# A change to a kernel

A Trainium2 kernel in Tile. Each change is traced through the code before it is run; then its result is given, and at the end why.

## The inputs

From the reference program:

~~~python
D_MODEL = 1024
BATCH = 1
SEQ = 256
DEPTH = 4
N_MIXERS = 4
HEAD_DIM = 64
RMS_EPS = 1e-6
NEG_INF = -1e30
TINY = 1e-30
Q_BLOCK = 128
A_HEADS = D_MODEL // HEAD_DIM
A_KV_HEADS = A_HEADS // 4
A_GROUP = A_HEADS // A_KV_HEADS
A_CMP_BLOCK = 32
A_CMP_STRIDE = 16
A_CMP_HIDDEN = 4 * HEAD_DIM
A_SEL_BLOCK = 64
A_SEL_TOPK = 16
A_WINDOW = 512
A_Q_BLOCK = 64
A_FORCE_BONUS = 1e3
A_SPLITS = (A_HEADS * HEAD_DIM,) + (A_KV_HEADS * HEAD_DIM,) * 6 + (3 * A_HEADS, D_MODEL)
A_IN = sum(A_SPLITS)
B_HEADS = D_MODEL // (2 * HEAD_DIM)
B_IN = 4 * D_MODEL
C_PATTERNS = ((128, 1), (512, 4), (2048, 16))
C_GROUPS = 3
C_HEADS = 4
C_V_DIM = D_MODEL // C_HEADS
C_Q_BLOCK = 64
C_IN = 2 * C_GROUPS * C_HEADS * HEAD_DIM + 2 * D_MODEL
D_HEADS = D_MODEL // HEAD_DIM
D_IN = 4 * D_MODEL
DEPTH_2 = 1
GRID_W = 64
NA_HEADS = 8
NA_HEAD_DIM = 64
NA_WIN_ROWS_MAX = 8
NA_WIN_COLS = 16
NA_WIDTH = NA_HEADS * NA_HEAD_DIM
MLA_HEADS = 8
MLA_Q_RANK = 256
MLA_KV_RANK = 128
MLA_NOPE_DIM = 64
def setup_inputs(seed=0):
    out = dict(first_inputs(seed))
    for name, value in second_inputs(seed + 1).items():
        if name != "x":
            out[name + "_2"] = value
    return out
def setup_inputs(seed=0):
    import zlib
    import numpy as np
    out = dict(_drawn_inputs(seed))
    spreads = {}
    factors = {'a_cmp_pos_k': 3.764,
     'b_lambda': 3.749,
     'b_sub_gain': 3.378,
     'b_ada_2': 4.562,
     'g_norm1_2': 8.0,
     'w_in_2': 3.036,
     'g_na_q_2': 8.0,
     'g_na_k_2': 8.0,
     'na_rpb_2': 8.0,
     'g_q_lat_2': 8.0,
     'w_uq_2': 8.0,
     'g_kv_lat_2': 8.0,
     'w_ukv_2': 4.933,
     'g_mla_q_2': 8.0,
     'g_mla_k_2': 8.0,
     'w_proj_na_2': 4.07,
     'w_proj_mla_2': 4.943,
     'w_out_2': 3.256,
     'g_norm2_2': 32.714,
     'e_bias_2': 12.843}
    for name, (base, spread) in spreads.items():
        noise = np.random.default_rng([zlib.crc32(name.encode()), seed]).standard_normal(out[name].shape)
        drawn = base * np.exp(spread * noise) if base else spread * noise
        out[name] = jnp.asarray(drawn.astype(out[name].dtype))
    for name, factor in factors.items():
        out[name] = (out[name] * factor).astype(out[name].dtype)
    return out
~~~

## The kernel

This version passes the check below. Parts that the changes do not touch are left out, as marked.

~~~python
import math
from contextlib import ExitStack
import numpy as np
import concourse.bass as bass
import concourse.tile as tile
from concourse import mybir
from concourse._compat import with_exitstack
F32 = mybir.dt.float32
F32R = mybir.dt.float32r
I32 = mybir.dt.int32
BF16 = mybir.dt.bfloat16
AF = mybir.ActivationFunctionType
# ... lines 13 to 15 left out
P = 128
S = 256
D = 1024
# ... lines 19 to 158 left out
    big = np.float32(BIG)
# ... lines 160 to 188 left out
class Kernel:
    NHL = 3
    NRAW = 3
    NB, NS = 34, 66
    def __init__(self, ctx, tc, ins, out, stop=None):
# ... lines 194 to 198 left out
        self.wp = ctx.enter_context(tc.tile_pool(name="wp", bufs=1, reuse_waits="tile"))
# ... lines 200 to 212 left out
    def copy(self, out, in_, eng=None):
        if eng is None:
            self.flip ^= 1
            eng = "av"[self.flip]
# ... lines 217 to 220 left out
    def split(self, hi, lo, src):
        self.cut = self.nc.scalar.activation(hi, src, AF.Copy)
        self.nc.vector.tensor_tensor(lo, src, hi.bitcast(F32), OP.subtract)
# ... lines 224 to 241 left out
    def stream_init(self):
# ... lines 243 to 249 left out
        self.raw, self.hl = {}, {}
        self.CH = 2048
    def stream_dma(self):
# ... lines 253 to 258 left out
        src = self.ins["w_all"][self.offs[i]:self.offs[i] + P * n].rearrange("(p n) -> p n", p=P)
        for c in (slice(0, n // 2), slice(n // 2, n)) if i == 0 else (slice(0, n),):
            self.nc.sync.dma_start(t[:, c], src[:, c])
        self.raw[i] = t
        self.n_dma += 1
    def stream_split(self):
# ... lines 265 to 275 left out
        else:
# ... lines 277 to 284 left out
            self.hl[i] = (v(hi), v(lo))
        self.stream_dma()
    lo_pool = True
    def get(self, name, ahead=True):
# ... lines 289 to 292 left out
        while (i not in self.hl or (ahead and len(self.hl) < self.NHL - 1)) and self.n_split < len(CHUNKS):
            self.stream_split()
        self.n_get += 1
        return self.hl.pop(i)
# ... lines 297 to 318 left out
    def proj_t(self, name, x, evac, nct=2):
        hi, lo = self.get(name)
        nk = hi.shape[1]
        for c0 in range(0, hi.shape[2] // P, 2):
            a = self.acc()
            av = a.rearrange("p (i t) -> p i t", i=2)
            for i in range(2):
                c = slice((c0 + i) * P, (c0 + i + 1) * P)
                for k in range(nk):
                    for j, (w, u) in enumerate(((hi, 0), (hi, 1), (lo, 0))):
                        self.nc.tensor.matmul(av[:, i, :], w[:, k, c], x[u][:, k, :],
# ... lines 330 to 332 left out
            evac(c0, av)
    def proj_n(self, names, x, evac):
        a, k0 = [], 0
        for nn, name in enumerate(names):
            hi, lo = self.get(name)
            nk, n = hi.shape[1], hi.shape[2]
            for tt in range(2):
                if nn == 0:
                    a.append(self.acc())
                for k in range(nk):
                    for j, (w, u) in enumerate(((hi, 0), (hi, 1), (lo, 0))):
# ... lines 344 to 350 left out
    def proj_rows(self, names, evacs):
        w = [self.get(n, ahead=False) for n in names]
        for tt in range(2):
            for (hi, lo), evac in zip(w, evacs):
                a = self.acc()
                n = hi.shape[2]
                for k in range(KT):
                    for j, (ww, u) in enumerate(((hi, 0), (hi, 1), (lo, 0))):
# ... lines 359 to 423 left out
    def transpose_u(self, tt, u):
        for j in range(2):
# ... lines 426 to 429 left out
            self.split(d(self.x[0]), d(self.x[1]), b.rearrange("p (k t) -> p k t", k=4))
    def out_proj(self, gt, evac):
        w = [self.get("out", ahead=False) for _ in range(4)]
        for tt in range(2):
            for hf in range(2):
                a = self.acc()
                for i in range(2):
                    hi, lo = w[2 * hf + i]
                    for k in range(4):
                        for j, (ww, u) in enumerate(((hi, 0), (hi, 1), (lo, 0))):
                            self.nc.tensor.matmul(a, gt[u][:, 4 * i + k, tt * P:(tt + 1) * P], ww[:, k, :],
                                                  start=(i == 0 and k == 0 and j == 0), stop=(i == 1 and k == 3 and j == 2))
                evac(tt, hf, a)
    def post_norm(self, layer):
# ... lines 444 to 448 left out
        def evac(tt, hf, a):
            if hf == 0:
                st[tt] = self.rowp.tile([P, D], F32, tag="scr", name="scr", bufs=3), self.row_sums()
            y, ss = st[tt]
            c = slice(512 * hf, 512 * hf + 512)
            sq = self.rowp.tile([P, 512], BF16, tag="sq", name="sq", bufs=1)
            self.square(sq, a, ss, hf)
            nc.vector.tensor_tensor(y[:, c], a, gp[:, c], OP.mult)
            if hf == 0:
# ... lines 458 to 464 left out
    def late_pools(self):
# ... lines 466 to 468 left out
        self.ap_ = self.ap_scope.enter_context(self.tc.tile_pool(name="ap", bufs=1, reuse_waits="tile"))
# ... lines 470 to 475 left out
    def neg_bias(self, src, slope, n=S):
        b = self.ap_.tile([P, S], F32, tag="nb", name="nb", bufs=2)
        self.nc.gpsimd.tensor_scalar(b[:, :n], src, slope, 0.0, op0=OP.mult, op1=OP.add)
# ... lines 479 to 537 left out
    def layer_a(self):
# ... lines 539 to 547 left out
        cp = ctx.enter_context(self.tc.tile_pool(name="cmp", bufs=1, reuse_waits="tile"))
        w2 = cp.tile([P, 2, 2, 64], F32, name="w2")
        nc.scalar.dma_start(w2[:, 0], self.ins["w2k"].rearrange("p (k c) -> p k c", k=2))
        nc.scalar.dma_start(w2[:, 1], self.ins["w2v"].rearrange("p (k c) -> p k c", k=2))
        hid = cp.tile([64, 2, 256], F32, name="hid")
        def compress(i, nm, pos):
            xt = cp.tile([P, 4, S], F32, tag="xt", name="xt")
            def evac(c0, a):
                for ct in range(2):
                    for b in range(2):
                        h = 2 * ct + b
                        src = a[b * 64:(b + 1) * 64, ct, :]
                        nc.scalar.activation(xt[0:64, h, :], src, AF.Copy)
                        nc.vector.tensor_copy(xt[64:128, h, 0:S - 1], src[:, 1:S])
            self.drain(self.proj_t(nm, self.x, evac))
            blk = cp.tile([P, 16, 60], F32, tag="blk", name="blk")
            for h in range(4):
                s0 = xt[:, h, :]
                src = bass.AP(tensor=s0.tensor, offset=s0.offset, ap=[s0.ap[0], [2, 16], [16, 15]])
                nc.vector.tensor_tensor(blk[:, :, h * 15:(h + 1) * 15], src,
                                        pos[:, :, None].to_broadcast([P, 16, 15]), OP.add)
            both = cp.tile([P, 16, P], F32R, tag="both", name="both", bufs=2)
            nc.gpsimd.memset(both.bitcast(F32), 0.0)
            self.split(both[:, :, 0:60], both[:, :, 64:124], blk)
            return both
        def hidden(i, nm, both):
            a = self.acc()
            for half in range(2):
                hi, lo = self.get(nm)
                for k in range(8):
                    for w in (hi, lo):
                        nc.tensor.matmul(a[:, :256], both[:, half * 8 + k, :], w[:, k, :],
                                         start=(half == 0 and k == 0 and w is hi), stop=(half == 1 and k == 7 and w is lo))
            t = cp.tile([64, 256], F32, tag="ht", name="ht")
# ... lines 582 to 586 left out
        def evac_k(br):
            def f(c0, a):
                for ct in range(2):
                    for b in range(2):
                        g = 2 * ct + b
                        src = a[b * 64:(b + 1) * 64, ct, :]
                        for o in range(2):
                            self.split(kcat[o * 64:(o + 1) * 64, 0, g, br, :], kcat[o * 64:(o + 1) * 64, 1, g, br, :], src)
# ... lines 595 to 606 left out
        def evac_q(g):
            def f(c0, a):
                for ct in range(2):
                    for b in range(2):
                        hh = 2 * ct + b
                        t = self.ap_.tile([P, S], F32R, tag=f"q{hh}", name=f"q{hh}", bufs=2)
                        src = a[b * 64:(b + 1) * 64, ct, :]
                        nc.scalar.activation(t[0:64], src, AF.Copy, scale=-0.125)
                        nc.vector.scalar_tensor_tensor(t[64:128], src, -0.125, t[0:64].bitcast(F32),
# ... lines 616 to 620 left out
        for k in range(KT):
            for j, (w, u) in enumerate(((hi, 0), (hi, 1), (lo, 0))):
                nc.tensor.matmul(a[:48, :S], w[:, k, :], self.x[u][:, k, :], start=(k == 0 and j == 0), stop=(k == KT - 1 and j == 2))
        gl = cp.tile([48, S], F32, name="gl")
# ... lines 625 to 629 left out
        for tt in range(2):
# ... lines 631 to 633 left out
        ge = cp.tile([64, 2, 256], F32, name="ge")
# ... lines 635 to 643 left out
        hT = cp.tile([P, 2, 2, 64], F32, name="hT")
# ... lines 645 to 649 left out
        src = a[:64, 0:60].rearrange("p (g n) -> p g n", g=4)
        for o in range(2):
            self.split(kcc[o * 64:(o + 1) * 64, 0, :, 0:15], kcc[o * 64:(o + 1) * 64, 1, :, 0:15], src)
# ... lines 653 to 692 left out
        def s2(u):
# ... lines 694 to 705 left out
            pt = self.ap_.tile([P, 2, 2, 4, P], F32, tag="pt", name="pt", bufs=1)
            pct = self.ap_.tile([16, 4, P], F32, tag="pct", name="pct", bufs=1)
            for br in range(2):
                for kt in range(qt + 1):
# ... lines 710 to 712 left out
                    self.copy(pt[:, br, kt], b.rearrange("p (h q) -> p h q", h=4))
# ... lines 714 to 717 left out
            st[u] = (pt, pct)
        def s3(u):
            g, qt = u
            pt, pct = st.pop(u)
            o = self.bank("o", 1)
            nc.tensor.matmul(o[:64], vc[:, g, :], pct[:15], start=True, stop=False)
            for br in range(2):
                for kt in range(qt + 1):
                    nc.tensor.matmul(o[:64], vn[:, kt, br, g * 64:(g + 1) * 64], pt[:, br, kt], start=False,
# ... lines 727 to 734 left out
            self.split(gt[0][:, 2 * g:2 * g + 2, qs], gt[1][:, 2 * g:2 * g + 2, qs], gf)
# ... lines 736 to 743 left out
    def layer_b(self):
# ... lines 745 to 786 left out
        def s2(h):
# ... lines 788 to 798 left out
            pt = self.ap_.tile([P, 3, P], F32, tag="pt", name="pt", bufs=2)
            self.copy(pt, b[:, :384].rearrange("p (k q) -> p k q", q=P))
            st[h] = pt
        def s3(h):
            pt = st.pop(h)
            o = self.bank("o", 1)
            hs = slice(h * P, (h + 1) * P)
            nc.tensor.matmul(o[:, :P], pt[:, 0], vn[:, 0, hs], start=True, stop=True)
            nc.tensor.matmul(o[:, P:S], pt[:, 1], vn[:, 0, hs], start=True, stop=False)
            nc.tensor.matmul(o[:, P:S], pt[:, 2], vn[:, 1, hs], start=False, stop=True)
# ... lines 809 to 817 left out
        def s4(h):
# ... lines 819 to 821 left out
            self.split(gt[0][:, h, :], gt[1][:, h, :], b[:, :S])
# ... lines 823 to 828 left out
    def layer_c(self):
# ... lines 830 to 859 left out
        def s2(h):
# ... lines 861 to 878 left out
            pt = self.ap_.tile([P, 384], F32, tag="pt", name="pt", bufs=3)
            self.copy(pt, b[:, :384])
            st[h] = pt
        def s3(h):
            pt = st.pop(h)
            o = self.bank("o", 1)
            ov = o.rearrange("p (j q) -> p j q", j=2)
            for j in range(2):
                c = slice(h * 256 + j * P, h * 256 + (j + 1) * P)
                nc.tensor.matmul(ov[:, j, :], vn[:, 0, c], pt[:, 0:S], start=True, stop=False)
                nc.tensor.matmul(ov[:, j, P:], vn[:, 1, c], pt[:, S:], start=False, stop=True)
            gf = self.ap_.tile([P, 2, S], F32, tag="gf", name="gf", bufs=2)
            nc.vector.scalar_tensor_tensor(gf, ov, 0.5, zs[:, 2 * h:2 * h + 2, :], op0=OP.mult, op1=OP.mult)
            self.split(gt[0][:, 2 * h:2 * h + 2, :], gt[1][:, 2 * h:2 * h + 2, :], gf)
# ... lines 893 to 897 left out
    def layer_d(self):
# ... lines 899 to 948 left out
        def s3(h):
# ... lines 950 to 957 left out
            if h % 2:
# ... lines 959 to 961 left out
                self.split(gt[0][:, j, :], gt[1][:, j, :], gf)
# ... lines 963 to 997 left out
    def mod_norm(self, gain, i):
# ... lines 999 to 1002 left out
        def norm(tt):
# ... lines 1004 to 1007 left out
            for j in range(2):
# ... lines 1009 to 1020 left out
                self.split(d(self.x[0]), d(self.x[1]), f)
# ... lines 1022 to 1043 left out
    def block_2(self):
# ... lines 1045 to 1050 left out
        self.ap_ = scope.enter_context(self.tc.tile_pool(name="nap", bufs=1, reuse_waits="tile"))
# ... lines 1052 to 1066 left out
        def evac_qk(i, dst, gain):
            t = self.ap_.tile([P, 2, 4, 64], F32, tag="qn", name="qn", bufs=3)
            def f(tt, a):
                self.copy(t[:, tt], a.rearrange("p (h d) -> p h d", h=4), "av"[tt])
# ... lines 1071 to 1095 left out
        def n2(h):
# ... lines 1097 to 1100 left out
            pt = self.ap_.tile([P, 2, S], F32, tag="pt", name="pt", bufs=2)
# ... lines 1102 to 1105 left out
            self.copy(pt, b.rearrange("p (k q) -> p k q", k=2))
            st[h] = pt
        def pv(v, dst):
            def f(h):
                pt = st.pop(h)
# ... lines 1111 to 1114 left out
                for kt in range(2):
                    nc.tensor.matmul(o[r, :S], v(h, kt), pt[:, kt], start=(kt == 0), stop=(kt == 1))
                if h % 2:
                    self.split(dst[0][:, h // 2, :], dst[1][:, h // 2, :], o[:, :S])
# ... lines 1119 to 1129 left out
        self.ap_ = lat_scope.enter_context(self.tc.tile_pool(name="latp", bufs=1, reuse_waits="tile"))
# ... lines 1131 to 1135 left out
        def evac_lat(tt, a):
# ... lines 1137 to 1144 left out
            for u in range(2):
# ... lines 1146 to 1152 left out
                for j, g in enumerate((self.gql[:, 0:1], self.gql[:, 1:2], self.gkvl)):
                    nc.vector.tensor_scalar(f[:, j], b[:, j * P:(j + 1) * P], g, None, op0=OP.mult)
                ts = slice(u * P, (u + 1) * P)
                self.split(qlT[0][:, :, ts], qlT[1][:, :, ts], f[:, 0:2])
                self.split(klT[0][:, :, ts], klT[1][:, :, ts], f[:, 2:3])
# ... lines 1158 to 1165 left out
        def evac_uq(i):
            t = self.ap_.tile([P, 2, 4, 96], F32, tag="mn", name="mn", bufs=2)
            def f(tt, a):
                self.copy(t[:, tt], a.rearrange("p (h d) -> p h d", h=4), "av"[tt])
# ... lines 1170 to 1175 left out
        def evac_ukv(i):
            t = self.ap_.tile([P, 2, 4, 96], F32, tag="mn", name="mn", bufs=2)
            def f(tt, a):
                av = a.rearrange("p (h d) -> p h d", h=4)
                nc.vector.tensor_copy(t[:, tt, :, 0:64], av[:, :, 0:64])
                nc.scalar.activation(vm[:, tt, 256 * i:256 * i + 256].rearrange("p (h d) -> p h d", h=4), av[:, :, 64:128], AF.Copy)
# ... lines 1182 to 1212 left out
        self.ap_ = mlap.enter_context(self.tc.tile_pool(name="mlap", bufs=1, reuse_waits="tile"))
# ... lines 1214 to 1220 left out
        def evac_pmla(i):
            def f(c0, a):
# ... lines 1223 to 1226 left out
                self.split(gt[0][:, c:c + 2, :], gt[1][:, c:c + 2, :], t)
# ... lines 1228 to 1237 left out
        def evac_y(tt, hf, a):
            c = slice(512 * hf, 512 * hf + 512)
# ... lines 1240 to 1242 left out
            if hf:
# ... lines 1244 to 1247 left out
    def route(self, sc, sel):
        nc, lp = self.nc, self.rp
        top = lp.tile([P, 2, 8, 8], F32, name="top")
        for tt in range(2):
# ... lines 1252 to 1260 left out
        for tt in range(2):
            nc.vector.max(g8[:, tt], gs[:, tt])
        nc.vector.memset(g8[:, :, 4:8], -mk)
        for tt in range(2):
# ... lines 1265 to 1271 left out
        for tt in range(2):
            nc.vector.max(t8[:, tt], sel[:, tt])
        for tt in range(2):
# ... lines 1275 to 1280 left out
        for tt in range(2):
            nc.tensor.matmul(b[:, 2 * P:3 * P], ob, m[:, tt, :], start=(tt == 0), stop=(tt == 1))
        for tt in range(2):
# ... lines 1284 to 1289 left out
        for c, src, shift in ((cnt, b[:, 2 * P:3 * P], self.crow), (cc, b[:, 3 * P:3 * P + 1], self.ccol)):
            nc.vector.tensor_tensor(c, src, shift, OP.subtract)
# ... lines 1292 to 1294 left out
        for i, lim in enumerate((0.0, 64.0)):
            nc.vector.tensor_scalar(junk, cnt, lim, 0.0, op0=OP.is_gt, op1=OP.add, accum_out=numf[:, i:i + 1])
        nc.vector.tensor_tensor(numf[:, 2:3], numf[:, 0:1], numf[:, 1:2], OP.subtract)
        num = self.mp.tile([1, 2], I32, name="num")
# ... lines 1299 to 1310 left out
        self.eid = self.mp.tile([1, n], I32, name="eid")
# ... lines 1312 to 1321 left out
        for tt in range(2):
            nc.vector.tensor_scalar(gt[:, tt].rearrange("p (c e) -> p c e", c=2), em[:, tt, None, :].to_broadcast([P, 2, E]),
                                    s[:, tt:tt + 1], 2.5, op0=OP.mult, op1=OP.mult)
        self.place = self.mp.tile([P, 2, n], F32, name="place")
        self.gsp = self.mp.tile([P, 2, n, 4], F32R, name="gsp")
        ti = lp.tile([P, 2], I32, name="token")
        nc.gpsimd.iota(ti, pattern=[[P, 2]], base=0, channel_multiplier=1)
# ... lines 1329 to 1331 left out
        for i, src in enumerate((pl, gt)):
            b = self.bank("t", 2)
            for tt in range(2):
                nc.tensor.transpose(b[:, tt * P:(tt + 1) * P], src[:, tt], self.ident)
# ... lines 1336 to 1342 left out
            else:
                self.split(self.gsp[:, :, :, 0], self.gsp[:, :, :, 1], bv)
# ... lines 1345 to 1367 left out
                nc.vector.scalar_tensor_tensor(u[:, c], self.h[:, tt, c], r, g[:, c], op0=OP.mult, op1=OP.mult)
                nc.vector.tensor_tensor(u[:, c], u[:, c], sh[:, c], OP.add)
            self.transpose_u(tt, u)
            self.us.append(u)
        return norm
    def moe(self):
        nc, tc = self.nc, self.tc
        self.mp = self.scope.enter_context(tc.tile_pool(name="mp", bufs=1, reuse_waits="tile"))
        self.g2row = self.mp.tile([P, D], F32, name="gate2")
        nc.scalar.dma_start(self.g2row, self.mrow[3:4, :].to_broadcast([P, D]))
        hn = [self.mp.tile([P, 2, D], F32R, name=f"hn{i}") for i in range(2)]
        route_scope = ExitStack()
        self.rp = route_scope.enter_context(tc.tile_pool(name="rp", bufs=1, reuse_waits="tile"))
        before, self.erow, self.ecol, self.crow, self.ccol, self.crow9, self.slot, self.enum = \
            self.take(self.rp, "consts_r", P, P, 1, P, 1, P, self.NB + self.NS, 1)
        self.iota, self.iota2 = self.take(self.mp, "consts_e", P, P)
        self.tri_b = self.rp.tile([P, P], BF16, name="tri_b")
        self.ones_b = self.rp.tile([P, P], BF16, name="ones_b")
        nc.gpsimd.tensor_copy(self.tri_b, before)
        nc.gpsimd.memset(self.ones_b, 1.0)
        y = [[self.bank("s", 3), self.bank("s", 3)], [self.bank("s", 3), self.bank("o", 1)]]
        us = self.us
        self.onehots = [self.mp.tile([P, 2, 4, P], F32R, name=f"ps{i}") for i in range(3)]
        eb = self.rp.tile([P, E], F32, name="eb")
        nc.gpsimd.dma_start(eb, self.ins["small"][384:448].rearrange("(o n) -> o n", o=1).to_broadcast([P, E]))
        sc = self.rp.tile([P, 2, E], F32, name="scores")
        sel = self.rp.tile([P, 2, E], F32, name="sel")
        sa = self.rp.tile([P, 2, S], F32, name="sa")
        at = [self.rp.tile([P, 2, S], F32R, name=f"sat{i}") for i in range(2)]
        def evac_router(tt, a):
            nc.scalar.activation(sc[:, tt], a, AF.Tanh, scale=0.5)
            nc.vector.tensor_scalar(sc[:, tt], sc[:, tt], 0.5, 0.5, op0=OP.mult, op1=OP.add)
            nc.vector.tensor_tensor(sel[:, tt], sc[:, tt], eb, OP.add)
        def evac_gate(tt, a):
            self.silu2(sa[:, tt], a)
        def evac_up(tt, a):
            nc.vector.scalar_tensor_tensor(sa[:, tt], a, 0.5, sa[:, tt], op0=OP.mult, op1=OP.mult)
            b = self.bank("t", 2)
            for f in range(2):
                nc.tensor.transpose(b[:, f * P:(f + 1) * P], sa[:, tt, f * P:(f + 1) * P], self.ident)
            ts = slice(tt * P, (tt + 1) * P)
            self.split(at[0][:, :, ts], at[1][:, :, ts], b[:, :S].rearrange("p (f t) -> p f t", f=2))
        self.proj_rows(["router", "sg", "su"], [evac_router, evac_gate, evac_up])
        num = self.route(sc, sel)
        self.hrow = self.dram.tile([S, D], F32, name="hrow")
        for tt in range(2):
            nc.sync.dma_start(self.hrow[tt * P:(tt + 1) * P, :], us[tt])
            self.split(hn[0][:, tt], hn[1][:, tt], us[tt])
        hi, lo = self.get("sd")
        for tt in range(2):
            for hf in range(2):
                for f in range(2):
                    for j, (w, u) in enumerate(((hi, 0), (hi, 1), (lo, 0))):
                        nc.tensor.matmul(y[tt][hf], at[u][:, f, tt * P:(tt + 1) * P], w[:, f, 512 * hf:512 * hf + 512],
                                         start=(f == 0 and j == 0), stop=False, skip_group_check=True)
        route_scope.close()
        self.row_scope.close()
        self.tb = [self.bank("t", 2) for _ in range(2)]
        self.ab = [self.bank("acc", 2) for _ in range(2)]
        self.ti = self.ai = 0
        self.units(num, hn, y)
        for tt in range(2):
            for hf in range(2):
                c = slice(512 * hf, 512 * hf + 512)
                t = self.yt[hf]
                nc.vector.tensor_tensor(t, y[tt][hf], self.g2row[:, c], OP.mult)
                nc.gpsimd.tensor_tensor(self.h[:, tt, c], self.h[:, tt, c], t, OP.add)
                nc.sync.dma_start(self.out[0, tt * P:(tt + 1) * P, c], self.h[:, tt, c])
    def units(self, num, hn, y):
        nc, tc = self.nc, self.tc
        NB, NS = self.NB, self.NS
        mp = self.scope.enter_context(tc.tile_pool(name="up", bufs=1, reuse_waits="tile"))
        raw = [self.wp.tile([P, self.CH], F32, tag="raw", name=f"eraw{i}", bufs=self.NRAW) for i in range(3)]
        hl = [[self.wp.tile([P, self.CH], F32R, tag=t, name=f"e{t}{i}", bufs=self.NHL) for i in range(3)] for t in ("hi", "lo")]
        self.u_tiles()
        f2 = "p (k n) -> p k n"
        xm = [mp.tile([P, KT * 2 * S], F32R, name=f"xm{i}") for i in range(2)]
        xb = [self.x, [xm[0][:, i * KT * S:(i + 1) * KT * S].rearrange(f2, k=KT) for i in range(2)]]
        xs = [xm[i].rearrange("p (k i n) -> p k i n", k=KT, i=4) for i in (1, 0)]
        ps = self.onehots
# ... lines 1448 to 1453 stand in the diff
        xr = [mp.tile([P, D], F32, name=f"xr{i}") for i in range(2)]
        ix = [mp.tile([P, 1], I32, name=f"ix{i}") for i in range(2)]
        at = [[mp.tile([P, 2, P], F32R, name=f"at{i}{p}") for p in range(2)] for i in range(2)]
        ats = [mp.tile([P, 2, 2, 64], F32R, name=f"ats{i}") for i in range(2)]
        yo = [mp.tile([P, D], F32R, name=f"yo{i}") for i in range(2)]
        n_big = nc.values_load(num[0:1, 0:1], min_val=0, max_val=31, skip_runtime_bounds_check_because="2048 places in all")
        n_small = nc.values_load(num[0:1, 1:2], min_val=0, max_val=E, skip_runtime_bounds_check_because="one per expert at most")
        col = lambda big, u: u if big else NB + u
        size = lambda big: 31 if big else E
        def load(big, u, j, h):
            e = nc.sync.value_load(self.eid[0:1, col(big, u):col(big, u) + 1], min_val=0, max_val=E - 1)
            src = half([None, None, self.ins["w_exp"][bass.ds(e, 1), :, 4096:6144].rearrange("o p n -> p (o n)")], j, h) if j == 2 else \
                self.ins["w_exp"][bass.ds(e, 1), :, 2048 * j + 1024 * h:2048 * j + 1024 * h + 1024].rearrange("o p n -> p (o n)")
            nc.sync.dma_start(half(raw, j, h), src)
        def half(t, j, h):
            if j < 2:
                return t[j][:, 1024 * h:1024 * h + 1024]
            return t[j].rearrange("p (f c) -> p f c", f=2)[:, :, 512 * h:512 * h + 512]
        def hi(j, h):
            nc.scalar.activation(half(hl[0], j, h), half(raw, j, h), AF.Copy)
        def lo(j, h, eng):
            eng.tensor_tensor(half(hl[1], j, h), half(raw, j, h), half(hl[0], j, h).bitcast(F32), OP.subtract)
# ... lines 1476 to 1481 stand in the diff
                c = col(big, u)
                eng.tensor_scalar(t[:, tt], iota, self.place[:, tt, c:c + 1], None, op0=OP.is_equal)
        def places(big, u):
            t = pm[u // 2 % 2][:, :, u % 2] if big else ps[u // 4 % 3][:, :, u % 4]
            b = self.tbank()
            for tt in range(2):
                nc.tensor.transpose(b[:, tt * P:(tt + 1) * P], t[:, tt].bitcast(F32), self.ident)
            for tt in range(2):
                nc.tensor.matmul(b[:, S:S + 4], t[:, tt], self.gsp[:, tt, col(big, u), :], start=(tt == 0), stop=(tt == 1))
            if big:
                V.tensor_copy(ix[u % 2], b[:, S + 2:S + 3])
            V.tensor_copy(pt[u % 5], b[:, :S])
            V.tensor_reduce(gc[u % 5], b[:, S:S + 2], AX.X, OP.add)
        def gather(big, g, k0, part, eng, bank=self.tbank):
            b = bank()
            for k in range(2):
                for tt in range(2):
                    m = pm[g % 2][:, tt] if big else ps[g % 3][:, tt, :, 0:64]
                    nc.tensor.matmul(b[:, k * S:(k + 1) * S], hn[part][:, tt, (k0 + k) * P:(k0 + k + 1) * P], m,
                                     start=(tt == 0), stop=(tt == 1))
            if big:
                self.copy(xb[g % 2][part][:, k0:k0 + 2, :], b.rearrange("p (k n) -> p k n", k=2), eng)
            else:
                for k in range(2):
                    self.copy(xs[g % 2][:, k0 + k, :, 64 * part:64 * part + 64],
                              b[:, k * S:(k + 1) * S].rearrange("p (i n) -> p i n", i=4), eng)
        def fetch(u):
            G.indirect_dma_start(out=xr[u % 2], out_offset=None, in_=self.hrow,
                                 in_offset=bass.IndirectOffsetOnAxis(ap=ix[u % 2][:, :1], axis=0))
        def cols(u, j):
            b = self.tbank()
            for k in range(4):
                nc.tensor.transpose(b[:, k * P:(k + 1) * P], xr[u % 2][:, (4 * j + k) * P:(4 * j + k + 1) * P], self.ident)
            x = [t[:, 4 * j:4 * j + 4, (u % 2) * P:(u % 2 + 1) * P] for t in xb[u // 2 % 2]]
            self.split(x[0], x[1], b.rearrange("p (k n) -> p k n", k=4))
        def wide(big, u, a, c):
            ww = w(c, KT)
            o = a[:, c * 256:(c + 1) * 256]
            for k in range(KT):
                if big:
                    x = [t[:, k, (u % 2) * P:(u % 2 + 1) * P] for t in xb[u // 2 % 2]]
                    for j, (q, p) in enumerate(((0, 0), (0, 1), (1, 0))):
                        nc.tensor.matmul(o, x[p], ww[q][:, k, :], start=(k == 0 and j == 0), stop=(k == KT - 1 and j == 2))
                else:
                    for q in range(2):
                        nc.tensor.matmul(o, xs[u // 4 % 2][:, k, u % 4, :], ww[q][:, k, :],
                                         start=(k == 0 and q == 0), stop=(k == KT - 1 and q == 1))
        def act(big, a):
            if big:
                nc.scalar.activation(sv[:, 0], a[:, 0:256], AF.Silu)
                V.tensor_tensor(av, a[:, 256:512], sv[:, 0], OP.mult)
            else:
                t = sv[0:64].rearrange("p i n -> p (i n)")
                nc.scalar.activation(t, a[64:128], AF.Copy)
                V.tensor_tensor(t, a[0:64], t, OP.add)
                hi(1, 0)
                nc.scalar.activation(av[0:64], sv[0:64, 0], AF.Silu)
# ... lines 1539 to 1582 stand in the diff
            steps = [(2 * i, p) for p in range(2)] if not big and 4 * (g + 1) < n else []
            gath = lambda e: steps and gather(big, g + 1, *steps.pop(0), e)
# ... lines 1585 to 1597 stand in the diff
            hi(0, 1)
            lo(0, 1, G)
            load(big, nxt(2), 0, 1)
# ... lines 1601 to 1613 stand in the diff
            lo(1, 0, V)
            load(big, nxt(2), 1, 0)
            if not big:
                places(big, u)
            for v in range(0 if u == 0 else u + 2, u + 3):
# ... lines 1619 to 1626 stand in the diff
            load(big, nxt(2), 1, 1)
            if o < n:
                onehot(big, o, G)
            for h in range(2):
                hi(2, h)
                lo(2, h, G)
                load(big, nxt(1), 2, h)
        def chain(big, u=0):
            with tc.If((n_big if big else n_small) > u) as c:
# ... lines 1636 to 1646 stand in the diff
        banks = self.tbank, self.abank
        for u in range(2):
            onehot(True, u)
        for k0 in range(0, KT, 2):
            for p in range(2):
                gather(True, 0, k0, p, "av"[p], banks[k0 // 2 % 2])
        for j in range(2):
            for h in range(2):
                hi(j, h)
                lo(j, h, V if h else G)
                load(True, 1, j, h)
        for u in range(8):
            onehot(False, u)
        for k0 in range(0, KT, 2):
            for p in range(2):
                gather(False, 0, k0, p, "av"[p], banks[k0 // 2 % 2])
        for u in range(2, 4):
            onehot(True, u)
        self.ms.enter_context(tc.manual_schedule())
        chain(True)
        nc.scalar.preload_act_table_set("silu_and_others")
        chain(False)
    def finish(self):
        self.nc.sync.dma_start(self.out.rearrange("b (t p) d -> p (b t) d", p=P), self.h)
    def run(self):
        tc = self.tc
        self.ms = self.ctx.enter_context(ExitStack())
        self.setup()
        layers = [self.layer_a, self.layer_b, self.layer_c, self.layer_d, self.block_2, self.moe]
        for i, f in enumerate(layers):
            if self.stop is not None and i >= self.stop:
                break
            if i == 4:
                mod_scope.close()
            if i == 0:
                row_scope, mod_scope = ExitStack(), ExitStack()
                self.row_scope = row_scope
                self.rowp = row_scope.enter_context(tc.tile_pool(name="rowp", bufs=1, side="right"))
                self.modp = mod_scope.enter_context(tc.tile_pool(name="modp", bufs=1, reuse_waits="tile"))
                self.mrow = self.dram.tile([4, D], F32, name="mrow")
            with ExitStack() as s:
                self.lp = s.enter_context(tc.tile_pool(name="lp", bufs=1, reuse_waits="tile"))
                self.scope = s
                if i == 0:
                    norm = self.pre_norm(0)
                    for tt in range(2):
                        norm(tt)
                    with tc.issue_after(self.normed.ins), tc.issue_after(self.cut.ins):
                        self.setup_late()
                f()
        if self.stop is not None and self.stop < 6:
            row_scope.close()
            self.finish()
@with_exitstack
def tile_kernel(ctx, tc, ins, out, stop=None):
    Kernel(ctx, tc, ins, out, stop).run()
def kernel(**inputs):
    import concourse.bacc as _bacc
    from concourse.bass_utils import run_bass_kernel_spmd as _run
    arrays = lay_out(inputs)
    nc = _bacc.Bacc("TRN2", target_bir_lowering=False, num_devices=1)
    ins = {k: nc.dram_tensor(f"in_{k}_dram", a.shape, mybir.dt.from_np(a.dtype), kind="ExternalInput").ap()
           for k, a in arrays.items()}
    out = nc.dram_tensor("out_0_dram", (1, S, D), F32, kind="ExternalOutput").ap()
    with tile.TileContext(nc) as tc:
        tile_kernel(tc, ins, out)
    r = _run(nc, [{f"in_{k}_dram": a for k, a in arrays.items()}], core_ids=[0])
    return r.results[0]["out_0_dram"]
~~~

## The check

Each version is built for the chip and then run in the instruction-level simulator with its race detector on. The run must end, and the outputs must be finite and agree with the reference within bounds. A version can fail by a data race, a semaphore race, a deadlock, NaN or inf, wrong values, a read of memory that it has not written, or a refusal by the build. The simulator fills memory that was never written with NaN and refuses most reads of bytes that still belong to an earlier tile. Tile gives a tile its slot at its first write; tiles of one tag take their slots in the order in which the code first writes them, while other ready work may be reordered; a deadlock over slots is found when the kernel is built. The race detector takes semaphore waits and drains, with what follows from them, as order. Queue order serves between TensorE's matmuls and transposes, except in the row-tile case below; on another engine it does not order a compute instruction's write after an earlier compute instruction's read, whatever the distance. It also counts as data races, when nothing orders them, two engines on one PSUM bank and 32-partition quadrant, reads included; two matmuls from different row tiles of one tiling mode into one bank and quadrant; and two Pool instructions in which different Q7 cores both read or both write the same 16 partitions, the cores being counted from each operand's start partition. A wait on an engine's compute instruction covers its earlier compute instructions. Most reads of SBUF or PSUM bytes last written under another tensor's name are refused, padding included.

## Change 1, to the kernel above

~~~diff
--- before.py
+++ after.py
@@ -1448,6 +1448,8 @@
         pm = [ps[2][:, i].rearrange("p (t u) n -> p t u n", t=2) for i in range(2)]
         pt = [mp.tile([P, S], F32R, name=f"pt{i}") for i in range(5)]
         gc = [mp.tile([P, 1], F32, name=f"gc{i}") for i in range(5)]
+        cp = [mp.tile([P, S], F32R, name=f"cp{i}") for i in range(2)]
+        cg = mp.tile([P, 1], F32, name="cg")
         sv = mp.tile([P, 2, 256], F32, name="sv")
         self.yt = [sv.rearrange("p i n -> p (i n)"), mp.tile([P, 512], F32, name="yt2")]
         av = mp.tile([P, 256], F32, name="av")
@@ -1476,6 +1478,8 @@
         V, G = nc.vector, nc.gpsimd
         def w(j, nk):
             return [hl[q][j].rearrange("p (k c) -> p k c", k=nk) for q in range(2)]
+        def left(big, u):
+            return (big, u) if big or u >= 0 else (None, u)
         def onehot(big, u, eng=V):
             t, iota = (pm[u // 2 % 2][:, :, u % 2], self.iota) if big else (ps[u // 4 % 3][:, :, u % 4], self.iota2)
             for tt in range(2):
@@ -1539,44 +1543,58 @@
                 V.tensor_tensor(av[0:64], av[0:64], sv[0:64, 1], OP.mult)
         def turn(big, u):
             b = self.tbank()
-            n = P if big else 64
+            n = 64 if big is False else P
             for f in range(2):
                 nc.tensor.transpose(b[:, f * n:(f + 1) * n], av[:n, f * P:(f + 1) * P], self.ident[:n, :n])
             src = b[:, :2 * n].rearrange("p (f t) -> p f t", f=2)
-            if big:
-                self.split(at[u % 2][0], at[u % 2][1], src)
-            else:
+            if big is False:
                 t = ats[u % 2]
                 self.split(t[:, :, 0], t[:, :, 1], src)
+            else:
+                self.split(at[u % 2][0], at[u % 2][1], src)
         def down(big, u, hf):
             d = w(2, 2)
             a = self.abank()
             c = slice(512 * hf, 512 * hf + 512)
             for f in range(2):
-                if big:
-                    for j, (q, p) in enumerate(((0, 0), (0, 1), (1, 0))):
-                        nc.tensor.matmul(a, at[u % 2][p][:, f, :], d[q][:, f, c], start=(f == 0 and j == 0), stop=(f == 1 and j == 2))
-                else:
+                if big is False:
                     for q in range(2):
                         nc.tensor.matmul(a, ats[u % 2][:, f].rearrange("p h n -> p (h n)"), d[q][:, f, c],
                                          start=(f == 0 and q == 0), stop=(f == 1 and q == 1))
-            g = gc[u % 5]
+                else:
+                    for j, (q, p) in enumerate(((0, 0), (0, 1), (1, 0))):
+                        nc.tensor.matmul(a, at[u % 2][p][:, f, :], d[q][:, f, c], start=(f == 0 and j == 0), stop=(f == 1 and j == 2))
+            g = cg if big is None else gc[u % 5]
             nc.scalar.activation(yo[0][:, c], a, AF.Copy, scale=g)
             V.scalar_tensor_tensor(yo[1][:, c], a, g, yo[0][:, c].bitcast(F32), op0=OP.mult, op1=OP.subtract)
         def combine(big, u, hf):
+            m = cp[u + 2] if big is None else pt[u % 5]
             for tt in range(2):
                 for p in range(2):
-                    nc.tensor.matmul(y[tt][hf], pt[u % 5][:, tt * P:(tt + 1) * P], yo[p][:, 512 * hf:512 * hf + 512],
+                    nc.tensor.matmul(y[tt][hf], m[:, tt * P:(tt + 1) * P], yo[p][:, 512 * hf:512 * hf + 512],
                                      start=False, stop=False, skip_group_check=True)
-        def last(big, u):
-            if u:
-                for hf in range(2):
-                    combine(big, u - 1, hf)
-            turn(big, u)
+        def save(n):
+            for i in range(2):
+                if n + i < 2:
+                    V.memset(cp[i], 0.0)
+                else:
+                    V.tensor_copy(cp[i], pt[(n - 2 + i) % 5])
+            if n:
+                V.tensor_copy(cg, gc[(n - 1) % 5])
+            else:
+                for t in (cg, av, hl[0][2], hl[1][2]):
+                    V.memset(t, 0.0)
+            if n < 2:
+                for t in yo:
+                    V.memset(t, 0.0)
+        def last(u):
             for hf in range(2):
-                down(big, u, hf)
+                combine(*left(False, u - 1), hf)
+            turn(*left(False, u))
             for hf in range(2):
-                combine(big, u, hf)
+                down(*left(False, u), hf)
+            for hf in range(2):
+                combine(*left(False, u), hf)
         def unit(big, u):
             n = size(big)
             g, i = divmod(u, 4)
@@ -1585,13 +1603,15 @@
             rows = lambda j: 2 <= u + 1 < n and cols(u + 1, j)
             nxt = lambda d: min(u + d, (NB if big else NS) - 1)
             o = u + 4 if big else u + 8
+            one = left(big, u - 1) if u or not big else None
+            two = left(big, u - 2) if u > 1 or not big else None
             a = self.abank()
             wide(big, u, a, 0)
-            if u:
-                turn(big, u - 1)
+            if one:
+                turn(*one)
             gath("v")
-            if u > 1:
-                combine(big, u - 2, 0)
+            if two:
+                combine(*two, 0)
             hi(0, 0)
             lo(0, 0, V)
             load(big, nxt(2), 0, 0)
@@ -1601,13 +1621,13 @@
             wide(big, u, a, 1)
             if big:
                 rows(0)
-            if u > 1:
-                combine(big, u - 2, 1)
+            if two:
+                combine(*two, 1)
             act(big, a)
             if big:
                 hi(1, 0)
-            if u:
-                down(big, u - 1, 0)
+            if one:
+                down(*one, 0)
             if big:
                 rows(1)
             gath("v")
@@ -1619,8 +1639,8 @@
                 if big and v < n:
                     places(big, v)
             hi(1, 1)
-            if u:
-                down(big, u - 1, 1)
+            if one:
+                down(*one, 1)
             if big and u + 2 < n:
                 fetch(u + 2)
             lo(1, 1, V)
@@ -1636,11 +1656,15 @@
                 unit(big, u)
                 if u + 1 < size(big):
                     chain(big, u + 1)
+                elif big:
+                    save(u + 1)
                 else:
-                    last(big, u)
-            if u:
-                with c.Else():
-                    last(big, u - 1)
+                    last(u)
+            with c.Else():
+                if big:
+                    save(u)
+                else:
+                    last(u - 1)
         for j in range(3):
             for h in range(2):
                 load(True, 0, j, h)
~~~

### Trace

1. The hunks.
- Hunk 1: new SBUF tiles `cp0`, `cp1` ([128, 256] F32R) and `cg` ([128, 1] F32) in pool `up`.
- Hunk 2: `left(big, u)` maps a small unit with u < 0 to `(None, u)`.
- Hunk 3: `turn` and `down` treat `None` as big; `down` scales by `cg` and `combine` reads `cp[u + 2]` for `None`. New `save(n)` copies `pt`, `gc` into `cp`, `cg` or zeroes `cp`, `cg`, `av`, `hl[0][2]`, `hl[1][2]`, `yo`. `last` is called by the small chain only.
- Hunks 4 to 6: `one` and `two` replace the tests `u` and `u > 1` in `unit`.
- Hunk 7: the big chain ends in `save`, the small chain in `last`; the `Else` now exists at u = 0 too.

2. What is pending when the big chain ends after n units? `unit(True, n-1)` runs `turn`/`down` for n-2 and `combine` for n-3. So `yo` holds the down result of unit n-2, `av` holds the activation of n-1, and `combine(n-2)` and all of n-1's tail remain. `save(n)` copies `pt[(n-2+i) % 5]` and `gc[(n-1) % 5]`. For n = 7: `cp0` = `pt[0]` (unit 5), `cp1` = `pt[1]` (unit 6), `cg` = `gc[1]` (unit 6). Could those slots be overwritten already? Unit 6 runs `places` for v = 8, slot 3; slots 0 and 1 are next written for v = 10 and 11. For n = 31: `pt[4]` (29), `pt[0]` (30), and `v < n` stops `places` at 30. The saved slots are the right ones.

3. Small unit 0: `one` = (None, -1), `two` = (None, -2). Order: `wide(0)`, `turn(None,-1)` reads all 128 rows of `av` and writes `at[-1 % 2]` = `at[1]`; `combine(None,-2,0/1)` reads `cp[0]` and `yo`; `act(False)` overwrites `av[0:64]` after the turn; `down(None,-1,hf)` reads `at[1]`, scales by `cg`, rewrites `yo` after both combines; `places(False, 0)` writes `pt[0]`, `gc[0]`, which are no longer needed. Small unit 1: `two` = (None,-1), so `combine` reads `cp[1]` and `yo` before `down(False,0,0)` rewrites it. Unit 2 on: `left` returns (False, u) as before. Reads and writes keep the former pipeline order.

4. Does `down(None,-1)` find big unit n-1's down weights in `hl[*][2]`? In `unit(u)` the `down(u-1)` calls come before `hi(2, h)`, which converts raw[2]; hence `hl[2]` leaves unit u holding unit u's weights, and `load(big, nxt(1), 2, h)` refills only `raw`. `hi(2,h)` of small unit 0 stands after both downs. After `chain(True)` only `preload_act_table_set` and `chain(False)` are issued, and the big chain's last loads use columns `nxt(1)`, `nxt(2)` of the big range. This fits `eid` holding the small experts in the big columns following n_big; the lines that fill `eid` are left out. The diff changes no load and no `hi`/`lo` call except the zeroing in `save(0)`. With n = 0, raw[2] (column 0) is untouched and `hl[2]` was never written, so the zeroing gives `down` a defined zero operand.

5. The small chain's ends. `last(-1)` (n_small = 0): `combine(None,-2)`, `turn(None,-1)`, `down(None,-1)`, `combine(None,-1)`: the old `last(True, n-1)` on saved copies. `last(0)`: `combine(None,-1)` with `cp1`, then unit 0's tail. `last(63)`: plain small indices. Every pending combine runs exactly once.

6. Unwritten reads. n = 0: `cp0`, `cp1`, `cg`, `av`, `hl[2]`, `yo` zeroed; contributions are zero. n = 1: `cp0` zeroed, `cp1` = `pt[0]`, `yo` zeroed, so zero times zero and no NaN enters `y`; `av` was fully written by `act(True)`. n ≥ 2: `yo` fully written by `down(0, 0/1)` in unit 1. Every path through the big chain executes one `save`, so `cp` and `cg` are written under their own names before the first read. PSUM: `turn` and `down` use `tbank`/`abank` with `start=True` on the first matmul; the `y` banks get no new `start`.

7. The activation table. `preload_act_table_set("silu_and_others")` formerly followed `last`; the moved work uses only `AF.Copy`, which the Trainium skill, "ScalarE: Activation LUTs", says is carried in every set. No table fault follows.

8. Legality of the new operands. `V.tensor_copy(cp[i], pt[...])` is SBUF to SBUF, F32R to F32R, with the F32R source read without a bitcast. Everywhere else a non-matmul reader of an F32R tile is given `.bitcast(F32)`: `hi.bitcast(F32)` in `split`, `yo[0][:, c].bitcast(F32)`, `t[:, tt].bitcast(F32)`. More pointed: `V.memset(cp[i], 0.0)`, and the memsets of `hl[0][2]`, `hl[1][2]` and `yo`, target F32R tiles directly. The one printed memset of an F32R tile is written `nc.gpsimd.memset(both.bitcast(F32), 0.0)`. Is a memset with a float32r output accepted? The Trainium skill does not say; "DMA: Bandwidth & Descriptors" only notes that float32r is treated as a type of its own at a DMA destination. `tensor_copy`, `tensor_scalar` and `activation` into F32R tiles appear in the passing code; memset into one does not, and the author's bitcast at that single place points to a refused form. `save(0)` and `save(1)` are traced at build whatever the data, so a refusal would be met on every run. This suspicion is not closed by any printed line.

9. Slots and first writes. `hl[0][2]`, `hl[1][2]` (tags `hi`, `lo`, third of three slots) had their first write inside the `If` of unit 0; they now also have one in its new `Else`, and `cp`, `cg` are first written in deeply nested branches, in 32 places. The order hl[·][0], [1], [2] within a tag stays, since 0 and 1 are written before the chain. `yo` and `av` were already first written inside branches. No cycle over slots appears.

10. Ordering. The chains run under `tc.manual_schedule()`; whether dependency waits cross the two chains is decided by the builder. `V.tensor_copy(cg, ...)` is read later as ScalarE's `scale` and VectorE's pointer scalar, in a different conditional block. `cp` is read by TensorE likewise. `pt`, `gc` and `hl` already crossed branch boundaries through tracked tile accesses, and `raw`/`hl` crossed from chain to chain. The `save` memsets of `yo` and `hl[2]` have no earlier reader on those paths. No unordered pair shows in the printed lines.

11. Space: 2 × 1024 + 4 bytes, about 2.1 KiB per partition after `rp` and `rowp` are closed; the total cannot be formed.

12. Weighing. Indices, values and initialisation trace clean on all paths in steps 2 to 6. The open item is step 8: memsets and a copy on F32R tiles without the F32 view that the code uses for such accesses, met at build before anything runs, with space in step 11 as a lesser cause of the same kind. A race across the chains ranks below, as only possible. The forecast is a refusal by the build, held with moderate confidence; if the F32R memset is accepted, the version should pass.

Verdict before the run: the build refuses it (chance of passing: 42 in 100).

### Result

The version was refused by the build.

~~~text
AssertionError: memset: ap has dtype dt.float32r, which MEMSET cannot write (the compiler back end fails NEFF generation with NCC_IXCG864, an ISA check); memset a float32 bitcast of the access pattern instead, ap.bitcast(dt.float32), which fills it with the constant's float32 bits (a float32r matmul truncates the low 12 mantissa bits of whatever the tile holds)
  line 1690, in units: chain(True)
  line 1658, in chain: chain(big, u + 1)
  line 1665, in chain: save(u)
  line 1579, in save: V.memset(cp[i], 0.0)
~~~

## Trying a fix

Step 8 of the trace found this fault. Line 1579, `V.memset(cp[i], 0.0)`, reached from `save(u)` at line 1665, is its memset into an F32R tile. The memsets of `hl[0][2]`, `hl[1][2]` and `yo` share the slip and need the same float32 view.

~~~diff
--- before.py
+++ after.py
@@ -1577,5 +1577,5 @@
             for i in range(2):
                 if n + i < 2:
-                    V.memset(cp[i], 0.0)
+                    V.memset(cp[i].bitcast(F32), 0.0)
                 else:
                     V.tensor_copy(cp[i], pt[(n - 2 + i) % 5])
@@ -1583,9 +1583,9 @@
                 V.tensor_copy(cg, gc[(n - 1) % 5])
             else:
-                for t in (cg, av, hl[0][2], hl[1][2]):
+                for t in (cg, av, hl[0][2].bitcast(F32), hl[1][2].bitcast(F32)):
                     V.memset(t, 0.0)
             if n < 2:
                 for t in yo:
-                    V.memset(t, 0.0)
+                    V.memset(t.bitcast(F32), 0.0)
         def last(u):
             for hf in range(2):
~~~

Every F32R memset in `save` now has the form of `both.bitcast(F32)`, and zero has the same bits in either type. The recursion reaches `save(31)` down to `save(2)` before `save(1)`, so the F32R `tensor_copy` was already accepted while tracing. The refusal may have hidden a space shortage from 2052 bytes of new tiles, or a race through the new `Else` branches. Neither shows in the printed lines, so a pass is likely. Chance of passing: 80 in 100.

The patched version passed the check.

The run confirms that the `.bitcast(F32)` views are accepted, and that neither space nor a race blocked the version; the patched version was not run on a chip. The patch cures the fault for the check. It fills the same bytes with the same zeros, adds no order and gives up no part of the change. The view of `cp[i]` answers the refused line; no run tested the views of `yo`, `hl[0][2]` and `hl[1][2]` alone.

## Why change 1 failed

The deciding rule is the message's: MEMSET cannot write an access pattern of dtype float32r, while a float32 view of the same bytes is accepted. Both sides of every `tc.If` are traced at build, so the data play no part. Before the change no printed line broke the rule: the printed memset of an F32R tile went through `both.bitcast(F32)`.

On a chip. The build refuses this version, so no program exists and nothing reaches a chip.

The trace in hindsight. Step 8 decided it: it quoted the refused line and inferred the rule from the bitcast at the `both` memset, a guess that the message confirms. Its second suspect, the un-bitcast `V.tensor_copy(cp[i], pt[...])`, stands in the patched version and was no fault.

Two slips did not bear on the verdict. Step 11's 2 × 1024 + 4 = 2052 bytes is about 2.0 KiB, not 2.1. Step 6 gives `turn` a `start=True`, but `turn` issues only transposes, with no `start` argument.

The pass settles, for the check, the space of step 11, the slots of step 9 and the order across the chains of step 10. Step 4 rested on the left-out lines that fill `eid`. The paths for other counts of big units were likely not run.

To carry over. When a change adds a memset, look up the declared dtype of each target tile: the build refuses a memset on a float32r access pattern, so write it through `.bitcast(F32)`, even in a branch that the data may never take.
